# A change to a kernel

A Trainium2 kernel in raw Bass for eight cores. Each change is traced through the code before it is run; then its result is given, and at the end why.

## The inputs

From the reference program:

~~~python
D_MODEL = 1024
BATCH = 16
SEQ = 256
DEPTH = 2
DEC_BATCH = 8
DEC_SEQ = 1024
PAST_LEN = 512
GRID_W = 64
N_MIXERS = 2
N_ATTN_LAYERS = (DEPTH + 1) // 2
N_RET_LAYERS = DEPTH // 2
N_HEADS = 8
N_KV_HEADS = 2
HEAD_DIM = D_MODEL // N_HEADS
GROUP = N_HEADS // N_KV_HEADS
ROPE_BASE = 10000.0
Q_BLOCK = 128
RET_HEADS = 4
RET_DK = D_MODEL // RET_HEADS
RET_DV = D_MODEL // RET_HEADS
RET_CHUNK = 128
D_FF = 4 * D_MODEL
EPS = 1e-6
kernel_name = 'hybrid_flow_gqa_retention_prefix_step'
def setup_inputs(seed: int = 0) -> dict:
    key = jax.random.key(seed)
    ks = jax.random.split(key, 24)
    f32 = jnp.float32
    D = D_MODEL
    qkv_w = (N_HEADS + 2 * N_KV_HEADS) * HEAD_DIM
    ret_w = 2 * RET_HEADS * RET_DK + 2 * RET_HEADS * RET_DV
    gamma = 1.0 - 2.0 ** (-5.0 - jnp.arange(RET_HEADS, dtype=f32))
    base_logit = jnp.log(gamma) - jnp.log1p(-gamma)
    return {
        'x_prompt': jax.random.normal(ks[0], (BATCH, SEQ, D), f32),
        'x_sample': jax.random.normal(ks[1], (DEC_BATCH, DEC_SEQ, D), f32),
        'cache_k': jax.random.normal(ks[2], (DEC_BATCH, N_ATTN_LAYERS, PAST_LEN, N_KV_HEADS, HEAD_DIM), f32),
        'cache_v': jax.random.normal(ks[3], (DEC_BATCH, N_ATTN_LAYERS, PAST_LEN, N_KV_HEADS, HEAD_DIM), f32),
        'state_ret': 2.0 * jax.random.normal(ks[4], (DEC_BATCH, N_RET_LAYERS, 2, RET_HEADS, RET_DK, RET_DV), f32),
        'c': jax.random.normal(ks[5], (DEC_BATCH, D), f32),
        'c_ctx': jax.random.normal(ks[6], (D,), f32),
        'w_mod': 0.5 * D ** -0.5 * jax.random.normal(ks[7], (DEPTH, D, 6 * D), f32),
        'b_mod': 0.02 * jax.random.normal(ks[8], (DEPTH, 6 * D), f32),
        'norm_g': 1.0 + 0.02 * jax.random.normal(ks[9], (DEPTH, 2, D), f32),
        'attn_w_qkv': D ** -0.5 * jax.random.normal(ks[10], (N_ATTN_LAYERS, D, qkv_w), f32),
        'attn_q_norm': 1.0 + 0.02 * jax.random.normal(ks[11], (N_ATTN_LAYERS, HEAD_DIM), f32),
        'attn_k_norm': 1.0 + 0.02 * jax.random.normal(ks[12], (N_ATTN_LAYERS, HEAD_DIM), f32),
        'attn_w_o': D ** -0.5 * jax.random.normal(ks[13], (N_ATTN_LAYERS, N_HEADS * HEAD_DIM, D), f32),
        'ret_w_qkvg': D ** -0.5 * jax.random.normal(ks[14], (N_RET_LAYERS, D, ret_w), f32),
        'ret_decay_logit': base_logit[None, None, :] + 0.1 * jax.random.normal(ks[15], (N_RET_LAYERS, 2, RET_HEADS), f32),
        'ret_gn_w': 1.0 + 0.02 * jax.random.normal(ks[16], (N_RET_LAYERS, RET_HEADS * RET_DV), f32),
        'ret_w_o': (RET_HEADS * RET_DV) ** -0.5 * jax.random.normal(ks[17], (N_RET_LAYERS, RET_HEADS * RET_DV, D), f32),
        'mlp_w1': D ** -0.5 * jax.random.normal(ks[18], (DEPTH, D, D_FF), f32),
        'mlp_w2': D_FF ** -0.5 * jax.random.normal(ks[19], (DEPTH, D_FF, D), f32),
        'final_norm_g': 1.0 + 0.02 * jax.random.normal(ks[20], (D,), f32),
    }
~~~

## The kernel

This version passes the check below. Parts that the changes do not touch are left out, as marked.

~~~python
import numpy as np
from collections import deque
import concourse.bass as bass
import concourse.mybir as mybir
from concourse.bass_utils import run_bass_kernel_spmd
F32 = mybir.dt.float32
BF16 = mybir.dt.bfloat16
AF = mybir.ActivationFunctionType
ALU = mybir.AluOpType
NCORES = 8
D = 1024
NT = 1536
# ... lines 13 to 23 left out
    def of(self, key):
        self.count += self.step
        if self.first:
            assert key not in self.at, (self.name, key)
            self.at[key] = self.count
        else:
            assert self.at[key] == self.count, (self.name, key)
        return self.sem
# ... lines 32 to 35 left out
    def wait_ge(self, signal, key):
        if signal.first:
            return
        value = signal.at[key]
        if self.seen.get(signal.name, 0) < value:
            self.eng.wait_ge(signal.sem, value)
            self.seen[signal.name] = value
class Ring:
    def __init__(self, items):
        self.items = list(items)
# ... lines 46 to 50 left out
class Plan:
# ... lines 52 to 56 left out
        self.free = list(range(NSLOT))
        self.keep = 0
        self.slot = {}
        self.before = {}
        self.held = {}
        self.fill = deque()
        self.small = []
        self.queued = set()
        self.bank = Ring(range(8))
    def add(self, *step):
        self.steps.append(step)
    def prefetch(self):
        while self.pos < min(len(self.stream), self.hold) and len(self.free) > self.keep:
            b = self.stream[self.pos]
            s = self.free.pop(0)
            self.slot[b] = s
            self.before[b] = self.held.get(s)
            self.held[s] = b
            self.add("load", b)
            self.pos += 1
    def ensure(self, b):
        self.prefetch()
        assert b in self.slot, b
    def release(self, b):
        self.free.append(self.slot[b])
        self.prefetch()
    def pops(self, n):
# ... lines 84 to 107 stand in the diff
        self.ensure(b)
        self.queued.add(b)
        self.add("modq", b, gap)
        self.fill.extend([(b, i) for i in range(32)] + [(b, "end")] + [None] * gap)
# ... lines 112 to 121 left out
def make_plan():
    P = Plan()
    add = P.add
    G = {}
    front = [("mod", 0, hb) for hb in (0, 2, 1, 3)]
    mods = [("mod", 0, hb) for hb in range(4, 12)]
# ... lines 128 to 134 left out
    P.stream = front + [("q", b) for b in range(3)] + mods + [("wo", 0), ("wo", 1)] + mlp_blocks(0, extras0) \
        + [("wr", h, i) for h in range(4) for i in range(2)] + [("wro", 0), ("wro", 1)] + mlp_blocks(1, extras1)
    P.hold = 7
# ... lines 138 to 154 left out
    rope = {12: 8, 13: 9, 16: 0, 17: 1, 22: 18, 23: 19}
    later = [2, 3, 4, 5, 6, 7] + list(range(10, 18))
    G["rope"] = [rope[s] for s in sorted(rope)] + later
    extra = {s: [] for s in range(40)}
# ... lines 159 to 162 left out
    extra[15].append(("nstat", 2))
    for t, ss in ((1, (8, 8, 9, 9)), (2, (16, 17, 18, 18))):
        for i, s in enumerate(ss):
            extra[s] += [("nxr", t, (2 * i, 2 * i + 1)), ("nmd", t, (2 * i, 2 * i + 1))]
# ... lines 167 to 173 stand in the diff
    items = []
    short = [dict(h=h, t=2, q0=1024 + p * 256, kcs=[12 + 2 * p, 13 + 2 * p], pair=True, p=p) for p in range(2) for h in range(0, 8, 2)]
    for i, (t, h) in enumerate((t, h) for t in range(2) for h in range(8)):
        items.append(dict(h=h, t=t, q0=t * 512, kcs=list(range(12)), pair=False))
        if (i >= 1 and i % 2) or i == 12:
            if short:
                items.append(short.pop(0))
# ... lines 181 to 187 stand in the diff
    first = {}
    for m, (n, j) in enumerate(micro):
# ... lines 190 to 192 left out
    late = []
    last_f = {}
    def score(m):
        P.pops(2)
        add("S", m, scores.next())
# ... lines 198 to 204 stand in the diff
                last_f[it["h"], it["t"]] = (it["n"], a)
    def part(p, now):
# ... lines 207 to 213 stand in the diff
            qc, i = divmod(x, nk)
            if qc % 2 == 0 and i == 0:
                it["acc", qc // 2] = outs.next()
# ... lines 217 to 226 stand in the diff
            P.ensure(QK_BLOCK(s))
            add("qk0", s, main.next())
            G["qbank", s] = P.steps[-1][2]
# ... lines 230 to 242 stand in the diff
            elif e[0] == "cache":
                P.hold = 10 ** 6
                add("cache")
                P.prefetch()
            elif e[0] == "v":
                P.ensure(("q", 2))
                add(*e)
            elif e[0] == "rebank":
                main.items = [6, 7, 2, 3]
            elif e[0] == "release":
                P.release(e[1])
            elif e[0] == "score":
                score(e[1])
            else:
# ... lines 257 to 267 stand in the diff
        part(i - ahead, i)
    P.drain()
# ... lines 270 to 289 left out
    P.bank.i = 0
# ... lines 291 to 303 left out
        P.bank.items = list(range(7))
# ... lines 305 to 364 left out
        P.keep = 1 if l == 0 else 0
# ... lines 366 to 371 left out
    P.keep = 0
    P.bank.items = [7]
    pair, core, obank, scp, smal, onr, stage = Ring([0, 2]), Ring([6, 7]), Ring([4, 5]), Ring([0, 1]), Ring(range(4)), Ring(range(4)), Ring(range(3))
# ... lines 375 to 379 left out
        for i, (kind, t) in enumerate(order):
# ... lines 381 to 412 left out
    now = {}
    for _, _, e in timed:
# ... lines 415 to 457 left out
def program(nc, table):
    steps, G = make_plan()
    items, micro, first_micro, slot, before = G["items"], G["micro"], G["first"], G["slot"], G["before"]
    def din(name, shape):
        return nc.dram_tensor(name, shape, F32, kind="ExternalInput").ap()
    def dout(name, shape):
        return nc.dram_tensor(name, shape, F32, kind="ExternalOutput").ap()
# ... lines 465 to 468 left out
    d_wmod = din("w_mod", [2, 12, 128, 4096])
    d_wqkv = din("wqkv", [3, 128, 4096]); d_wo = din("wo", [2, 128, 4096])
# ... lines 471 to 477 stand in the diff
    o_ns = dout("ns", [2, 2, 4, 128, 512])
    source = {"mod": lambda l, i: d_wmod[l, i], "q": lambda i: d_wqkv[i], "wo": lambda i: d_wo[i], "w1": lambda l, i: d_w1[l, i],
# ... lines 480 to 482 left out
    wsl = nc.alloc_sbuf_tensor("wsl", [128, NSLOT, 4096], BF16)
    sqr = nc.alloc_sbuf_tensor("sqr", [128, 4, 512], BF16)
    rsr = nc.alloc_sbuf_tensor("rsr", [128, 4, 512], F32)
    tmr = nc.alloc_sbuf_tensor("tmr", [128, 3, 512], F32)
# ... lines 487 to 493 stand in the diff
    bmodt = cst[:, 16:112].rearrange("p (l c) -> p l c", l=2)
    ngt = cst[:, 112:144].rearrange("p (a b c) -> p a b c", a=2, b=2)
# ... lines 496 to 510 left out
    sqsum = nc.alloc_sbuf_tensor("sqsum", [128, 512], F32)
    smallt = nc.alloc_sbuf_tensor("smallt", [128, 4, 24], F32)
    arena = nc.alloc_sbuf_tensor("arena", [128, 74 * 512], BF16)
    ps = nc.alloc_psum_tensor("ps", [128, 8, 512], F32)
    def bf(off, n):
        return arena[:, off // 2: off // 2 + n]
    def f32(off, n):
        return arena[:, off // 2: off // 2 + 2 * n].bitcast(F32)
    def tsl(t):
        return slice(t * 512, (t + 1) * 512)
# ... lines 521 to 524 left out
    tabs = wsl[:, G["tabslot"], :].bitcast(F32)
    cosT, sinT = tabs[:, 0:1024], tabs[:, 1024:2048]
# ... lines 527 to 532 stand in the diff
    t2 = [tmr[:, 2, :], f32(65664 + 2048, 512)]
    ntm = [scr[:, 0:512], scr[:, 512:1024], maskf[:, 0:512], maskf[:, 512:1024], maskf[:, 1024:1536]]
# ... lines 535 to 557 left out
        return wsl[:, slot[b], :].rearrange("p (k n) -> p k n", k=8)
    def w4(b):
# ... lines 560 to 566 stand in the diff
    RCON, RCS, ROWI = (sig(n, 16) for n in ("rconst_in", "rcs_in", "rowi_in"))
    SMIN = [sig(f"state{d}_in", 16) for d in range(2)]
# ... lines 569 to 573 left out
    PMOD, MODD, GS = sig("mod_mm"), sig("mod_bias"), sig("mod_gain")
    RTA, RTD = sig("rtab_act"), sig("rtab_dve")
# ... lines 576 to 582 stand in the diff
    RQK, RT1, RT2, RR0, RROT, RPA = (sig(n) for n in ("r_qk_mm", "r_cos", "r_sin", "r_rot0", "r_rot", "r_qkP"))
    RFB, RVP, RVA, RGP, RGA = (sig(n) for n in ("r_qfb", "r_v_mm", "r_v", "r_g_mm", "r_g"))
# ... lines 585 to 602 left out
    def head_place(i):
        t, h = i // 10, QK_HEAD(i)
        return qT[:, h, tsl(t)] if i % 10 < 8 else kT[:, h, 512 + t * 512:512 + (t + 1) * 512]
    rope_at = {i: n for n, i in enumerate(G["rope"])}
# ... lines 607 to 625 left out
        kind = b[0]
# ... lines 627 to 643 left out
    def exps_read(m):
        n, j = micro[m]
        nk = len(items[n]["kcs"])
# ... lines 647 to 656 left out
    def pe_program():
        pe = Queue(nc.tensor)
        mm, tr = nc.tensor.matmul, nc.tensor.transpose
        back = {}
        small = deque()
        def take(bk):
            if bk in back:
                pe.wait_ge(*back[bk])
        def fill():
            if not small:
                return
            x = small.popleft()
            if x is None:
                return
            b, oc, kc = x
            if oc == 0 and kc == 0:
                pe.wait_ge(SLOT[slot[b]], b)
                take(7)
                back[7] = (MODD, b)
            ins = mm(ps[:, 7, oc * 2:oc * 2 + 2], w8(b)[:, kc, oc * 128:(oc + 1) * 128], scT[:, kc, :], start=kc == 0, stop=kc == 7)
            if oc == 3 and kc == 7:
                ins.then_inc(PMOD.of(b), 1)
        def rhs_ready(l, wn, t):
            for kc in range(8):
                pe.wait_ge(*h_ready(l, wn, t, kc))
        for st in steps:
# ... lines 683 to 690 stand in the diff
            elif kind == "mod":
                b, bk = a
# ... lines 693 to 719 left out
            elif kind == "qk1":
                i, bk = a
                take(bk)
# ... lines 723 to 735 stand in the diff
                pe.wait_ge(SLOT[slot["q", 2]], ("q", 2))
                for c in (2 * v, 2 * v + 1):
# ... lines 738 to 742 left out
            elif kind == "S":
                m, bk = a
                n, j = micro[m]
                it = items[n]
                h, t, kv = it["h"], it["t"], it["h"] // 4
                if it["pair"]:
                    q = qT[:, h:h + 2, it["q0"]:it["q0"] + 256]
                    pe.wait_ge(QKN, q_item(h + 1, 2))
# ... lines 751 to 763 left out
            elif kind == "PV":
                p, banks, ends = a
                n, j = micro[p]
                it = items[n]
                nk, kv = len(it["kcs"]), it["h"] // 4
                for x in range(8 * j, 8 * j + 8):
                    qc, i = divmod(x, nk)
# ... lines 771 to 775 left out
                    p0 = (4 + m) % 12 * 1024 + (i % 2) * 512 + qc * 128
                    pe.wait_ge(AE, m)
                    pe.wait_ge(CONS, "vone")
                    pe.wait_ge(CV0, 0)
                    pe.wait_ge(*val_block(it["kcs"][i]))
                    ins = mm(ps[:, bk, o0:o0 + 129], P24[:, p0:p0 + 128], V[:, it["kcs"][i], kv, 0:129], start=i == 0, stop=i == nk - 1)
                    if i == nk - 1 and qc % 2 == 1:
# ... lines 783 to 792 stand in the diff
                for c in range(2):
                    ins = tr(pb[:, c * 128:(c + 1) * 128], qn[:, n % 2, (2 * a_ + c) * 128:(2 * a_ + c + 1) * 128], identb[:])
                ins.then_inc(ATR.of((n, a_)), 1)
# ... lines 796 to 834 left out
            elif kind == "w1":
                l, g, oc, t, bk, _ = a
# ... lines 837 to 856 left out
            elif kind in ("rk", "rq"):
                h, t, half, pr = a
# ... lines 859 to 868 left out
            elif kind == "rv":
                h, t, half, pr = a
# ... lines 871 to 881 left out
            elif kind == "rg":
                h, t, half, pr = a
# ... lines 884 to 916 left out
            elif kind == "rupP":
                h, s, d, bk, _ = a
# ... lines 919 to 927 left out
            elif kind == "rc0":
                h, c, bk, _ = a
# ... lines 930 to 940 left out
            elif kind == "rc1":
                h, c, u, bk, _ = a
# ... lines 943 to 969 left out
    def act_program():
        act = Queue(nc.scalar)
        def ac(out, in_, func, **kw):
            return nc.scalar.activation(out=out, in_=in_, func=func, **kw)
# ... lines 974 to 981 left out
        for st in steps:
            kind, a = st[0], st[1:]
            if kind == "silu":
                act.wait_ge(CST, 0)
                ac(scT[:], cTt, AF.Silu).then_inc(SILU.of(0), 1)
            elif kind == "nsq":
                t, kcs = a
                for kc in kcs:
                    if sq_ready(0, 0, t, kc)[0] is NSQA:
                        act.wait_ge(XIN[t], 0)
                        ac(hT[:, kc, tsl(t)], xT[:, t, kc, :], AF.Square).then_inc(NSQA.of((0, 0, t, kc)), 1)
            elif kind in ("nstat", "tnst"):
# ... lines 994 to 1004 left out
                ac(rsr[:, ru, cs], ps[:, bk, 0:w], AF.Ln, bias=epsb[:, 0:1], scale=1.0 / D).then_inc(NLN.of(nid), 1)
                act.wait_ge(NLN, nid)
                ac(rsr[:, ru, cs], rsr[:, ru, cs], AF.Exp, scale=-0.5).then_inc(NRS.of(nid), 1)
# ... lines 1008 to 1011 left out
                        act.wait_ge(*xr_ready(t, kc))
                        modulate(0, 0, t, kc, xr_place(t, kc))
# ... lines 1014 to 1021 stand in the diff
                if i >= 4:
                    act.wait_ge(QKO, i - 4)
                ac(sqr[:, i % 4, :], ps[:, bk, :], AF.Square).then_inc(QKS.of(i), 1)
            elif kind == "qk1":
                i, bk = a
                if i % 2:
# ... lines 1028 to 1030 left out
                    if p >= 2:
                        act.wait_ge(QKN, i - 4)
                    ac(rp.rearrange("p (b n) -> p b n", b=2), ps[:, 4:6, :], AF.Ln, bias=epsb[:, 0:1], scale=1.0 / 128).then_inc(QKL.of(p), 1)
                    act.wait_ge(QKL, p)
                    ac(rp, rp, AF.Exp, scale=-0.5).then_inc(QKR.of(p), 1)
            elif kind == "qk2":
                i, bk = a
                if i >= 28:
                    kv = i - 28
                    act.wait_ge(QKN, i)
                    ac(kT[:, kv, 1536:2048], t1c if kv == 0 else ntm[4], AF.Copy).then_inc(KTA.of(kv), 1)
            elif kind == "v":
                v = a[0]
                if v >= 4:
                    act.wait_ge(VD, v)
                    ac(V[:, 4 + 2 * v:6 + 2 * v, :, 0:128], nvst[:, 2 * v - 8:2 * v - 6, :].rearrange("p c (h n) -> p c h n", h=2), AF.Copy).then_inc(VA.of(v), 1)
            elif kind == "S":
                m, bk = a
                u = (4 + m) % 12
# ... lines 1050 to 1056 stand in the diff
                    act.wait_ge(QKN, 29)
                ac(P24[:, u * 1024:(u + 1) * 1024].rearrange("p (b n) -> p b n", b=2), ps[:, bk:bk + 2, :], AF.Exp, scale=128.0 ** -0.5).then_inc(AE.of(m), 1)
            elif kind == "tnsq":
# ... lines 1060 to 1065 left out
                ac(SQ[norm + (part, kc)], xT[:, t, kc, c0:c0 + w], AF.Square).then_inc(NSQA.of(norm + (part, kc)), 1)
# ... lines 1067 to 1074 left out
            elif kind == "w1":
# ... lines 1076 to 1080 left out
                ac(rt[:, u, :], ps[:, bk, :], AF.Relu).then_inc(W1R.of((l, g, oc, t)), 1)
# ... lines 1082 to 1117 left out
            elif kind in ("rk", "rq"):
                h, t, half, pr = a
# ... lines 1120 to 1124 left out
            elif kind == "rv":
                h, t, half, pr = a
# ... lines 1127 to 1132 left out
            elif kind == "rg":
                h, t, half, pr = a
# ... lines 1135 to 1182 left out
    def dve_program():
        dve = Queue(nc.vector)
        def tt(out, in0, in1, op):
            return nc.vector.tensor_tensor(out=out, in0=in0, in1=in1, op=op)
# ... lines 1187 to 1192 left out
        cp = nc.vector.tensor_copy
# ... lines 1194 to 1212 left out
        for st in steps:
# ... lines 1214 to 1217 left out
            elif kind in ("mod", "modfin"):
                b = a[0]
                bk = a[1] if kind == "mod" else 7
                _, l, hb = b
# ... lines 1222 to 1234 left out
            elif kind == "nsq":
                t, kcs = a
                for kc in kcs:
                    if sq_ready(0, 0, t, kc)[0] is NSQD:
                        dve.wait_ge(XIN[t], 0)
                        tt(hT[:, kc, tsl(t)], xT[:, t, kc, :], xT[:, t, kc, :], ALU.mult).then_inc(NSQD.of((0, 0, t, kc)), 1)
            elif kind == "nxr":
                t, kcs = a
                for kc in kcs:
                    if xr_ready(t, kc)[0] is NXD:
# ... lines 1245 to 1247 left out
                        tt(xr_place(t, kc), xT[:, t, kc, :], rsr[:, t + 1, :], ALU.mult).then_inc(NXD.of((0, 0, t, kc)), 1)
# ... lines 1249 to 1252 left out
                        dve.wait_ge(*xr_ready(t, kc))
                        modulate(0, 0, t, kc, xr_place(t, kc))
# ... lines 1255 to 1262 stand in the diff
                gcol = 1 if i % 10 >= 8 else 0
                dve.wait_ge(QKR, i // 2)
# ... lines 1265 to 1268 left out
                else:
                    for kc in range(8):
                        dve.wait_ge(*h_ready(0, 0, 2, kc))
# ... lines 1272 to 1284 stand in the diff
                    tt(head_place(i), t1[n % 2], t2[n % 2], ALU.add).then_inc(QKAD.of(i), 1)
            elif kind == "v":
                v, bk = a
                dve.wait_ge(VP, v)
                if v < 4:
                    cp(V[:, 4 + 2 * v:6 + 2 * v, :, 0:128], ps[:, bk, :].rearrange("p (c h n) -> p c h n", c=2, h=2)).then_inc(VD.of(v), 1)
                else:
                    for kc in range(8):
                        dve.wait_ge(*h_ready(0, 0, 2, kc))
                    cp(nvst[:, 2 * v - 8:2 * v - 6, :], ps[:, bk, :].rearrange("p (c n) -> p c n", c=2)).then_inc(VD.of(v), 1)
            elif kind == "PV":
                p, banks, ends = a
                n, j = micro[p]
                for e in ends:
# ... lines 1299 to 1304 left out
                    nc.vector.reciprocal(rc, ov[:, :, 128]).then_inc(ARC.of((n, e)), 1)
                    dve.wait_ge(ARC, (n, e))
# ... lines 1307 to 1313 stand in the diff
                else:
                    dst = hT[:, it["h"], it["q0"] + e * 256:it["q0"] + (e + 1) * 256]
                dve.wait_ge(ATR, (n, e))
                cp(dst, ps[:, bk, 384:512].bitcast(BF16)).then_inc(AF_.of((n, e)), 1)
# ... lines 1318 to 1328 left out
            elif kind == "tnx":
# ... lines 1330 to 1332 left out
                for kc in (2 * i, 2 * i + 1):
# ... lines 1334 to 1336 left out
                    if norm[0] == "f":
                        stt(x, x, fngt[:, kc:kc + 1], rs, ALU.mult, ALU.mult).then_inc(NXF.of(nid + (kc,)), 1)
# ... lines 1339 to 1383 left out
            elif kind in ("rk", "rq"):
                h, t, half, pr = a
# ... lines 1386 to 1438 left out
            elif kind == "rc3":
# ... lines 1440 to 1444 left out
                tt(gv, ps[:, bk, :].bitcast(BF16)[:, 0:512].rearrange("p (k n) -> p k n", k=2), gv, ALU.mult).then_inc(RGV.of((h, c)), 1)
            elif kind == "rprep":
# ... lines 1447 to 1449 left out
                dve.wait_ge(CST, 0)
                for c in range(4 * i, 4 * i + 4):
                    ts(w4(b)[:, c % 4, :], w4(b)[:, c % 4, :], gnwt[:, c:c + 1], None, ALU.mult).then_inc(ROW.of(c), 1)
    def pool_program():
        pool = Queue(nc.gpsimd)
        def tt(out, in0, in1, op):
            return nc.gpsimd.tensor_tensor(out=out, in0=in0, in1=in1, op=op)
# ... lines 1457 to 1465 stand in the diff
                elif before[b] == "tabs":
                    pool.wait_ge(QKC, G["rope"][-1])
                    pool.wait_ge(QK2, G["rope"][-1])
# ... lines 1469 to 1485 left out
            elif kind == "nsq":
                t, kcs = a
                for kc in kcs:
                    if sq_ready(0, 0, t, kc)[0] is NSQP:
                        pool.wait_ge(XIN[t], 0)
                        tt(hT[:, kc, tsl(t)], xT[:, t, kc, :], xT[:, t, kc, :], ALU.mult).then_inc(NSQP.of((0, 0, t, kc)), 1)
            elif kind == "nxr":
                t, kcs = a
                for kc in kcs:
                    if xr_ready(t, kc)[0] is NXP:
                        if t == 2 and kc >= 5:
                            pool.wait_ge(*h_ready(0, 0, 2, kc - 5))
# ... lines 1498 to 1504 stand in the diff
                if n >= 2:
# ... lines 1506 to 1512 stand in the diff
                    pool.wait_ge(QK2, i)
                    tt(head_place(i), t1[n % 2], t2[n % 2], ALU.add).then_inc(QKAP.of(i), 1)
            elif kind == "tnsq":
                norm, part, kc, u = a
                if summed(norm, part) and 0 < kc < 6:
# ... lines 1518 to 1525 left out
                    tt(sq[5] if kc == 5 else sqsum[:, 0:w], sq[0] if kc == 1 else sqsum[:, 0:w], sq[kc], ALU.add).then_inc(NSA.of(sum_before), 1)
            elif kind == "cache":
                nc.gpsimd.dma_start(out=kT[:, :, 0:512], in_=d_ckT[:, :, :]).then_inc(CK.of(0), 16)
                for kv, s in ((0, CV0), (1, CV1)):
                    nc.gpsimd.dma_start(out=V[:, 0:4, kv, 0:128], in_=d_cv[:, kv * 128:(kv + 1) * 128].rearrange("(c p) n -> p c n", p=128)).then_inc(s.of(0), 16)
            elif kind == "rq":
                h, t, half, pr = a
# ... lines 1533 to 1544 left out
            elif kind == "rc1":
# ... lines 1546 to 1550 left out
                tt(sm[:, 16:18], sm[:, 16:18], mhalf[:], ALU.pow).then_inc(RPO.of((h, c, "rs")), 1)
                nc.gpsimd.tensor_scalar(out=sm[:, 18:20], in0=sm[:, 12:15:2], scalar1=-1.0, scalar2=None, op0=ALU.mult).then_inc(RPO.of((h, c, "neg")), 1)
                pool.wait_ge(RPO, (h, c, "neg"))
                tt(sm[:, 20:22], sm[:, 18:20], sm[:, 16:18], ALU.mult).then_inc(RPO.of((h, c, "shift")), 1)
    def sp_program():
        sp = Queue(nc.sync)
        dma = nc.sync.dma_start
        for st in steps:
            kind, a = st[0], st[1:]
            if kind == "front":
# ... lines 1561 to 1566 stand in the diff
                    sp.wait_ge(QKN, i)
                    dma(out=o_nkT[i - 28], in_=t1c if i == 28 else ntm[4]).then_inc(NKO[i - 28].of(0), 16)
            elif kind == "v":
                if a[0] == 5:
                    sp.wait_ge(VD, 5)
                    dma(out=o_nv.rearrange("(j p) c -> p j c", p=128), in_=nvst).then_inc(NVO.of(0), 16)
            elif kind == "rtab":
                if a[0] == 0:
                    for t in range(3):
                        sp.wait_ge(NST, (0, 1, t))
                    dma(out=rcv, in_=d_rconst[:, :]).then_inc(RCON.of(0), 16)
            elif kind == "rload":
                sp.wait_ge(NKO[0], 0)
                sp.wait_ge(QKN, 29)
                sp.wait_ge(KTA, 1)
                dma(out=f32(67584, 2048), in_=d_rcs[:, :]).then_inc(RCS.of(0), 16)
                dma(out=Rrowi, in_=d_rconst[:, 768:1024]).then_inc(ROWI.of(0), 16)
                for d in range(2):
                    dma(out=RSm[:, d].rearrange("p k n -> p (k n)"), in_=d_sr[d, 0]).then_inc(SMIN[d].of(0), 16)
            elif kind == "rinit":
                h = a[0]
                for d in range(2):
                    sp.wait_ge(RSM, (h - 1, 2, d))
                    sp.wait_ge(RSN, (h - 1, d, 3 if d == 0 else 0))
                    dma(out=RSm[:, d].rearrange("p k n -> p (k n)"), in_=d_sr[d, h]).then_inc(SMIN[d].of(h), 16)
# ... lines 1592 to 1595 left out
            elif kind == "tnx" and a[0][0] == "f":
                norm, part, i = a
                t, c0, w = NPART(part)
                sp.wait_ge(NXF, norm + (part, 2 * i + 1))
                dma(out=o_yT[:, t, 2 * i:2 * i + 2, c0:c0 + w], in_=xT[:, t, 2 * i:2 * i + 2, c0:c0 + w]).then_inc(YO.of((part, i)), 16)
        sp.wait_ge(YO, ((2, 256, 256), 3))
        for kv in range(2):
            sp.wait_ge(NKO[kv], 0)
        sp.wait_ge(NVO, 0)
        for u in range(3):
            sp.wait_ge(NSO[u], G["stored"][u])
# ... lines 1607 to 1617 left out
_CACHE = {}
def _rope_tables():
    n = np.arange(1024)
    rows = (n // 64).astype(np.float64)
    cols = (n % 64).astype(np.float64)
    f32_ = 10000.0 ** (-np.arange(32, dtype=np.float32) / 32).astype(np.float32)
# ... lines 1624 to 1642 stand in the diff
        a = (rows if p < 64 else cols).astype(np.float32) * f64_[p % 64]
        rcs[p, 0:1024] = np.cos(a); rcs[p, 1024:2048] = np.sin(a)
    rconst = np.zeros((128, 1028), np.float32)
    dd = np.arange(-128, 256, dtype=np.float32)[None, :] - np.arange(128, dtype=np.float32)[:, None]
    rconst[:, 0:384] = np.maximum(dd, 0.0)
    rconst[:, 384:768] = np.maximum(-dd, 0.0)
    rconst[:, 768:1024] = np.arange(1, 257, dtype=np.float32)[None, :]
# ... lines 1650 to 1658 stand in the diff
    r = v.reshape(lead + (8, 128))
    r = np.moveaxis(r, -1, 0)
    return np.ascontiguousarray(r)
def kernel(x_prompt, x_sample, cache_k, cache_v, state_ret, c, c_ctx, w_mod, b_mod, norm_g, attn_w_qkv, attn_q_norm,
           attn_k_norm, attn_w_o, ret_w_qkvg, ret_decay_logit, ret_gn_w, ret_w_o, mlp_w1, mlp_w2, final_norm_g):
    f = lambda a: np.ascontiguousarray(np.asarray(a, dtype=np.float32))
    if "nc" not in _CACHE:
# ... lines 1666 to 1688 stand in the diff
        cc = np.stack([c_ctx, c[i]], axis=0)
        cT = np.ascontiguousarray(cc.reshape(2, 8, 128).transpose(2, 1, 0).reshape(128, 16))
        m = dict(shared)
# ... lines 1692 to 1698 stand in the diff
    res = run_bass_kernel_spmd(nc, in_maps, core_ids=list(range(NCORES)))
    rr = res.results
# ... lines 1701 to 1707 stand in the diff
    return (y_prompt.astype(np.float32), y_sample.astype(np.float32), nk.astype(np.float32), nv.astype(np.float32), ns.astype(np.float32))
~~~

## The check

Each version is built for the chip and then run in the instruction-level simulator with its race detector on. The run must end, and the outputs must be finite and agree with the reference within bounds. A version can fail by a data race, a semaphore race, a deadlock, NaN or inf, wrong values, a read of memory that it has not written, or a refusal by the build. The simulator fills memory that was never written with NaN and refuses most reads of bytes that still belong to an earlier tile.

## Change 1, to the kernel above

~~~diff
--- before.py
+++ after.py
@@ -84,24 +84,13 @@
         while n > 0 and (self.fill or self.small):
             if not self.fill:
                 kind, x = self.small.pop(0)
-                if kind == "mod":
-                    self.spread(x, 4)
-                else:
-                    self.add("ropeq")
-                    self.fill.extend([("rot", x), None, None, None, ("rotfin", x), None, None])
+                assert kind == "mod"
+                self.spread(x, 8)
             x = self.fill.popleft()
             n -= 1
             if x is None:
                 continue
-            if x[0] == "rot":
-                self.add("qk3", x[1], 7)
-            elif x[0] == "rotfin":
-                self.add("qk4", x[1], 7)
-                if x[1] == self.last_rope:
-                    self.held[self.tabslot] = "tabs"
-                    self.free.append(self.tabslot)
-                    self.prefetch()
-            elif x[1] == "end":
+            if x[1] == "end":
                 self.add("modfin", x[0])
                 self.release(x[0])
     def spread(self, b, gap=12):
@@ -167,7 +156,7 @@
     extra[8].append(("cache",))
     for i, (s, bk) in enumerate(((9, 7), (9, 1), (14, 7), (18, 7), (30, 2), (31, 3))):
         extra[s].append(("v", i, bk))
-    extra[24].append(("rebank",))
+    extra[19].append(("rebank",))
     extra[24].append(("release", ("q", 0)))
     extra[28].append(("release", ("q", 1)))
     extra[31].append(("release", ("q", 2)))
@@ -181,7 +170,7 @@
     assert not short
     for n, it in enumerate(items):
         it["n"] = n
-        it["soon"] = n + 1 < len(items) and items[n + 1]["pair"]
+        it["before_short"] = n + 1 < len(items) and items[n + 1]["pair"]
     G["items"] = items
     micro = [(it["n"], j) for it in items for j in range(len(it["kcs"]) // 2)]
     G["micro"] = micro
@@ -198,7 +187,9 @@
     def due(n):
         while late and (n == 0 or late[0][0] <= n):
             _, it, a = late.pop(0)
-            add("F", it["n"], a, it["acc", a])
+            fills = 16 if it["before_short"] and a == 1 else 0
+            P.pops(fills)
+            add("F", it["n"], a, it["acc", a], fills)
             if it["pair"]:
                 last_f[it["h"] + a, 2] = (it["n"], a)
             else:
@@ -207,7 +198,6 @@
         n, j = micro[p]
         it = items[n]
         nk = len(it["kcs"])
-        P.pops(2)
         banks = {}
         ends = []
         for x in range(8 * j, 8 * j + 8):
@@ -217,10 +207,13 @@
             banks[qc // 2] = it["acc", qc // 2]
             if i == nk - 1 and qc % 2 == 1:
                 ends.append(qc // 2)
-                late.append((now + (1 if it["soon"] else 2), it, qc // 2))
+                late.append((now + (1 if it["before_short"] and qc == 3 else 2), it, qc // 2))
         add("PV", p, banks, tuple(ends))
-    for i in range(6):
-        extra[26 + i].append(("score", i))
+    for i, s in enumerate((20, 22, 23, 25, 27, 29)):
+        extra[s].append(("score", i))
+    def swap(n):
+        if n < len(G["rope"]):
+            add("qkd", G["rope"][n])
     main = Ring([0, 1, 2, 3, 6])
     for s in range(33):
         if s < 30:
@@ -230,13 +223,16 @@
         if 0 <= s - 1 < 30:
             add("qk1", s - 1, 4 + (s - 1) % 2)
         if s - 1 in rope:
-            add("qk4", rope[s - 1], G["rbank", rope[s - 1]])
+            add("qk4", rope[s - 1])
         if s % 2 and 0 <= s - 3 < 30:
             add("qk2", s - 3, G["qbank", s - 3])
             add("qk2", s - 2, G["qbank", s - 2])
+        if s == 11:
+            swap(0)
+            swap(1)
         if s in rope:
-            G["rbank", rope[s]] = 7
-            add("qk3", rope[s], G["rbank", rope[s]])
+            add("qk3", rope[s])
+            swap(sorted(rope).index(s) + 2)
         for e in extra[s]:
             if e[0] == "nstat":
                 add("nstat", e[1], 7)
@@ -257,11 +253,18 @@
                 add(*e)
     scores.items = [0, 2]
     ahead = 6
-    P.last_rope = later[-1]
-    P.small = [("rot", i) for i in later[:4]]
-    for n, b in enumerate(mods):
-        P.small += [("mod", b)] + [("rot", i) for i in later[4 + 2 * n:6 + 2 * n]]
+    P.small = [("mod", b) for b in mods]
     for i in range(ahead, len(micro) + ahead):
+        n, place = divmod(i - ahead, 5)
+        if place == 1 and n < len(later):
+            add("qk3", later[n])
+            swap(len(rope) + n + 2)
+        if place == 3 and n < len(later):
+            add("qk4", later[n])
+            if n == len(later) - 1:
+                P.held[P.tabslot] = "tabs"
+                P.free.append(P.tabslot)
+                P.prefetch()
         if i < len(micro):
             score(i)
         due(i)
@@ -471,7 +474,7 @@
     d_wr = din("wr", [4, 2, 128, 4096])
     d_wro = din("wro", [2, 128, 4096])
     d_w1 = din("w1", [2, 8, 128, 4096]); d_w2 = din("w2", [2, 8, 128, 4096])
-    d_tab = din("tab", [128, 128]); d_PT = din("PTm", [128, 128])
+    d_tab = din("tab", [128, 128])
     d_rcs = din("rcs", [128, 2048]); d_rconst = din("rconst", [128, 1028])
     o_yT = dout("yT", [128, 3, 8, 512])
     o_nkT = dout("nkT", [2, 128, 512]); o_nv = dout("nv", [512, 256])
@@ -487,7 +490,6 @@
     identf = nc.alloc_sbuf_tensor("identf", [128, 128], F32)
     identb = nc.alloc_sbuf_tensor("identb", [128, 128], BF16)
     onesb = nc.alloc_sbuf_tensor("onesb", [128, 128], BF16)
-    PTb = nc.alloc_sbuf_tensor("PTb", [128, 128], BF16)
     modT = nc.alloc_sbuf_tensor("modT", [128, 2, 48, 2], F32)
     cst = nc.alloc_sbuf_tensor("cst_sb", [128, 170], F32)
     cTt = cst[:, 0:16].rearrange("p (k n) -> p k n", n=2)
@@ -527,6 +529,7 @@
     scr = f32(57472, 2048)
     qn = bf(65664, 1024).rearrange("p (i n) -> p i n", i=2)
     ropetab, t1c = f32(69760, 128), f32(71808, 512)
+    swapped = [bf(73856, 512), sqsum[:, 0:256].bitcast(BF16), sqsum[:, 256:512].bitcast(BF16)]
     maskf = maskt[:].rearrange("p a n -> p (a n)")
     rq = [f32(41088, 1024), f32(41088 + 4096, 1024)]
     t1 = [tmr[:, 0, :], tmr[:, 1, :]]
@@ -560,7 +563,8 @@
         return wsl[:, slot[b], :].rearrange("p (k n) -> p k n", k=4)
     def sig(name, step=1):
         return Signal(nc, name, table, step)
-    CST, PTL, TAB, CK, CV0, CV1 = (sig(n, 16) for n in ("cst_in", "pt_in", "tab_in", "ck_in", "cv0_in", "cv1_in"))
+    CST, TAB, CK, CV0, CV1 = (sig(n, 16) for n in ("cst_in", "tab_in", "ck_in", "cv0_in", "cv1_in"))
+    SWAP = [sig(f"swapped{u}_in", 16) for u in range(3)]
     COST, SINT = sig("cos_table"), sig("sin_table")
     XIN = [sig(f"x{t}_in", 16) for t in range(3)]
     SLOT = [sig(f"slot{s}_in", 16) for s in range(NSLOT)]
@@ -576,7 +580,7 @@
     NSQA, NSQD, NSQP, NSA, NST = sig("sq_act"), sig("sq_dve"), sig("sq_pool"), sig("sq_added"), sig("norm_sum")
     NLN, NRS, NXD, NXP, NMA, NMD, NXF = (sig(n) for n in ("norm_ln", "norm_rs", "norm_x_dve", "norm_x_pool", "norm_h_act", "norm_h_dve", "final_x"))
     QKP, QKS, QKO, QKL, QKR, QKN = (sig(n) for n in ("qk_mm", "qk_sq", "qk_sum", "qk_ln", "qk_rs", "qk_normed"))
-    QKT, QKC, QK2, QKAD, QKAP, KTA = (sig(n) for n in ("qk_rot", "qk_cos", "qk_sin", "qk_roped_dve", "qk_roped_pool", "newk_cast"))
+    QKC, QK2, QKAD, QKAP, KTA = (sig(n) for n in ("qk_cos", "qk_sin", "qk_roped_dve", "qk_roped_pool", "newk_cast"))
     VP, VD, VA = sig("v_mm"), sig("v_dve"), sig("v_act")
     AS, AE, APV, ACC, ARC, AO, ATR, AF_ = (sig(n) for n in ("scores", "exps", "pv_part", "out_acc", "out_recip", "out_scaled", "out_tr", "out_hT"))
     PRP, XD, W1P, W1R, W1S, W2P = (sig(n) for n in ("proj_mm", "resid", "w1_mm", "w1_relu", "w1_sq", "w2_mm"))
@@ -683,8 +687,6 @@
             kind, a = st[0], st[1:]
             if kind == "modq":
                 small.extend([(a[0], oc, kc) for oc in range(4) for kc in range(8)] + [None] * (1 + a[1]))
-            elif kind == "ropeq":
-                small.extend([None] * 7)
             elif kind == "drain":
                 while small:
                     fill()
@@ -723,13 +725,6 @@
                 pe.wait_ge(QKS, i)
                 mm(ps[:, bk, :], onesb[:], sqr[:, i % 4, :], start=True, stop=True).then_inc(QKO.of(i), 1)
                 back[bk] = (QKL, i // 2)
-            elif kind == "qk3":
-                i, bk = a
-                take(bk)
-                pe.wait_ge(PTL, 0)
-                pe.wait_ge(QKN, i)
-                mm(ps[:, bk, :], PTb[:], head_place(i), start=True, stop=True).then_inc(QKT.of(i), 1)
-                back[bk] = (QK2, i)
             elif kind == "v":
                 v, bk = a
                 take(bk)
@@ -783,10 +778,10 @@
                         ins.then_inc(ACC.of((n, qc // 2)), 1)
                     elif x == 8 * j + 7:
                         ins.then_inc(APV.of(p), 1)
-                    if x % 4 == 3:
-                        fill()
             elif kind == "F":
-                n, a_, bk = a
+                n, a_, bk, fills = a
+                for _ in range(fills):
+                    fill()
                 pe.wait_ge(AO, (n, a_))
                 pe.wait_ge(IDB, 0)
                 pb = ps[:, bk, 384:512].bitcast(BF16)
@@ -1014,8 +1009,10 @@
             elif kind == "tables":
                 act.wait_ge(TAB, 0)
                 act.wait_ge(PMOD, ("mod", 0, 3))
-                ac(sinT[0:64].rearrange("p (r c) -> p r c", c=64), ropetab[0:64, 64:80].unsqueeze(2).broadcast_to([64, 16, 64]), AF.Copy)
-                ac(sinT[64:128].rearrange("p (r c) -> p r c", c=64), ropetab[64:128, 64:128].unsqueeze(1).broadcast_to([64, 16, 64]), AF.Copy).then_inc(SINT.of(0), 1)
+                for q0 in (0, 64):
+                    ac(sinT[q0:q0 + 32].rearrange("p (r c) -> p r c", c=64), ropetab[q0:q0 + 32, 64:80].unsqueeze(2).broadcast_to([32, 16, 64]), AF.Copy)
+                    ins = ac(sinT[q0 + 32:q0 + 64].rearrange("p (r c) -> p r c", c=64), ropetab[q0 + 32:q0 + 64, 64:128].unsqueeze(1).broadcast_to([32, 16, 64]), AF.Copy)
+                ins.then_inc(SINT.of(0), 1)
             elif kind == "qk0":
                 i, bk = a
                 act.wait_ge(QKP, i)
@@ -1050,7 +1047,7 @@
                 act.wait_ge(AS, m)
                 if m >= 12:
                     act.wait_ge(*exps_read(m - 12))
-                elif m == 0:
+                elif m == 4:
                     for kc in range(8):
                         act.wait_ge(*h_ready(0, 0, 2, kc))
                 elif m == 8:
@@ -1255,8 +1252,10 @@
             elif kind == "tables":
                 dve.wait_ge(TAB, 0)
                 dve.wait_ge(PMOD, ("mod", 0, 3))
-                cp(cosT[0:64].rearrange("p (r c) -> p r c", c=64), ropetab[0:64, 0:16].unsqueeze(2).broadcast_to([64, 16, 64]))
-                cp(cosT[64:128].rearrange("p (r c) -> p r c", c=64), ropetab[64:128, 0:64].unsqueeze(1).broadcast_to([64, 16, 64])).then_inc(COST.of(0), 1)
+                for q0 in (0, 64):
+                    cp(cosT[q0:q0 + 32].rearrange("p (r c) -> p r c", c=64), ropetab[q0:q0 + 32, 0:16].unsqueeze(2).broadcast_to([32, 16, 64]))
+                    ins = cp(cosT[q0 + 32:q0 + 64].rearrange("p (r c) -> p r c", c=64), ropetab[q0 + 32:q0 + 64, 0:64].unsqueeze(1).broadcast_to([32, 16, 64]))
+                ins.then_inc(COST.of(0), 1)
             elif kind == "qk2":
                 i, bk = a
                 t, h = i // 10, QK_HEAD(i)
@@ -1272,13 +1271,13 @@
                     dst = ntm[4]
                 stt(dst, ps[:, bk, :], qknt[:, gcol:gcol + 1], rq[i // 2 % 2][:, i % 2 * 512:i % 2 * 512 + 512], ALU.mult, ALU.mult).then_inc(QKN.of(i), 1)
             elif kind == "qk4":
-                i, bk = a
+                i = a[0]
                 t, h, n = i // 10, QK_HEAD(i), rope_at[i]
-                dve.wait_ge(QKT, i)
+                dve.wait_ge(SWAP[n % 3], (i, 1))
                 dve.wait_ge(SINT, 0)
                 if n >= 2:
                     dve.wait_ge(*roped(G["rope"][n - 2]))
-                tt(t2[n % 2], ps[:, bk, :], sinT[:, tsl(t)], ALU.mult).then_inc(QK2.of(i), 1)
+                tt(t2[n % 2], swapped[n % 3], sinT[:, tsl(t)], ALU.mult).then_inc(QK2.of(i), 1)
                 if h % 2 == 0:
                     dve.wait_ge(QKC, i)
                     dve.wait_ge(QK2, i)
@@ -1307,7 +1306,7 @@
                     tt(qn[:, n % 2, e * 256:(e + 1) * 256].rearrange("p (c n) -> p c n", c=2), ov[:, :, 0:128],
                        rc.unsqueeze(2).broadcast_to([128, 2, 128]), ALU.mult).then_inc(AO.of((n, e)), 1)
             elif kind == "F":
-                n, e, bk = a
+                n, e, bk, _ = a
                 it = items[n]
                 if it["pair"]:
                     dst = hT[:, it["h"] + e, it["q0"]:it["q0"] + 256]
@@ -1457,9 +1456,7 @@
         sum_before = None
         for st in steps:
             kind, a = st[0], st[1:]
-            if kind == "front":
-                nc.gpsimd.dma_start(out=PTb[:], in_=d_PT[:, :]).then_inc(PTL.of(0), 16)
-            elif kind == "load":
+            if kind == "load":
                 b = a[0]
                 if before[b] == "qf":
                     pool.wait_ge(RC1, (3, 3))
@@ -1498,7 +1495,7 @@
                         pool.wait_ge(NRS, (0, 0, t))
                         tt(xr_place(t, kc), xT[:, t, kc, :], rsr[:, t + 1, :], ALU.mult).then_inc(NXP.of((0, 0, t, kc)), 1)
             elif kind == "qk3":
-                i, bk = a
+                i = a[0]
                 t, n = i // 10, rope_at[i]
                 pool.wait_ge(QKN, i)
                 pool.wait_ge(COST, 0)
@@ -1506,7 +1503,7 @@
                     pool.wait_ge(*roped(G["rope"][n - 2]))
                 tt(t1[n % 2], head_place(i), cosT[:, tsl(t)], ALU.mult).then_inc(QKC.of(i), 1)
             elif kind == "qk4":
-                i, bk = a
+                i = a[0]
                 n = rope_at[i]
                 if QK_HEAD(i) % 2:
                     pool.wait_ge(QKC, i)
@@ -1561,6 +1558,14 @@
                 dma(out=cst[:], in_=d_cst[:, :]).then_inc(CST.of(0), 16)
                 dma(out=xT[:, 0], in_=d_xT[:, 0]).then_inc(XIN[0].of(0), 16)
                 dma(out=ropetab[:], in_=d_tab[:, :]).then_inc(TAB.of(0), 16)
+            elif kind == "qkd":
+                i = a[0]
+                n = rope_at[i]
+                sp.wait_ge(QKN, i)
+                if n >= 3:
+                    sp.wait_ge(QK2, G["rope"][n - 3])
+                for half in range(2):
+                    dma(out=swapped[n % 3][64 * half:64 * half + 64], in_=head_place(i)[64 - 64 * half:128 - 64 * half]).then_inc(SWAP[n % 3].of((i, half)), 16)
             elif kind == "qk2":
                 i, bk = a
                 if i >= 28:
@@ -1624,19 +1629,13 @@
     ang = np.zeros((128, 1024), np.float32)
     for p in range(128):
         fr = f32_[p % 32]
-        ang[p] = (rows if p < 64 else cols).astype(np.float32) * fr
+        ang[p] = (rows if p % 64 < 32 else cols).astype(np.float32) * fr
     tab = np.zeros((128, 128), np.float32)
-    for p0, cols_ in ((0, ang[0:64, 0:1024:64]), (64, ang[64:128, 0:64])):
+    for p0 in (0, 32, 64, 96):
+        cols_ = ang[p0:p0 + 32, 0:1024:64] if p0 % 64 == 0 else ang[p0:p0 + 32, 0:64]
         n_ = cols_.shape[1]
-        tab[p0:p0 + 64, 0:n_] = np.cos(cols_)
-        tab[p0:p0 + 64, 64:64 + n_] = np.sin(cols_)
-    P = np.zeros((128, 128), np.float32)
-    for m in range(128):
-        if m % 64 < 32:
-            P[m, m + 32] = -1.0
-        else:
-            P[m, m - 32] = 1.0
-    PT = np.ascontiguousarray(P.T)
+        tab[p0:p0 + 32, 0:n_] = np.cos(cols_)
+        tab[p0:p0 + 32, 64:64 + n_] = -np.sin(cols_) if p0 < 64 else np.sin(cols_)
     f64_ = 10000.0 ** (-np.arange(64, dtype=np.float32) / 64).astype(np.float32)
     rcs = np.zeros((128, 2048), np.float32)
     for p in range(128):
@@ -1650,9 +1649,12 @@
     pp = np.arange(128, dtype=np.float32)
     rconst[:, 1024] = -(255.0 - pp); rconst[:, 1025] = -(127.0 - pp)
     rconst[:, 1026] = -pp; rconst[:, 1027] = -(128.0 + pp)
-    return tab, PT, rcs, rconst
+    return tab, rcs, rconst
 _DK = np.concatenate([np.arange(0, 64), np.arange(128, 192), np.arange(64, 128), np.arange(192, 256)])
 _IDK = np.argsort(_DK)
+_HD = np.arange(128).reshape(2, 2, 32).transpose(1, 0, 2).reshape(128)
+_IHD = np.argsort(_HD)
+_QKV = np.concatenate([128 * h + _HD for h in range(10)] + [np.arange(1280, 1536)])
 def _pl(v):
     v = np.asarray(v, np.float32)
     lead = v.shape[:-1]
@@ -1666,23 +1668,23 @@
         _CACHE["nc"] = build()
         _CACHE["tabs"] = _rope_tables()
     nc = _CACHE["nc"]
-    tab, PT, rcs, rconst = _CACHE["tabs"]
+    tab, rcs, rconst = _CACHE["tabs"]
     x_prompt = f(x_prompt); x_sample = f(x_sample); cache_k = f(cache_k); cache_v = f(cache_v); state_ret = f(state_ret)
     c = f(c); c_ctx = f(c_ctx)
     wrp = f(ret_w_qkvg)[0].reshape(8, 128, 2, 2, 4, 256)
     wrp = np.stack([wrp[:, :, 0][..., _DK], wrp[:, :, 1]], axis=2)
     shared = {
         "w_mod": f(f(w_mod).reshape(2, 8, 128, 12, 512).transpose(0, 3, 2, 1, 4).reshape(2, 12, 128, 4096)),
-        "wqkv": f(f(attn_w_qkv)[0].reshape(8, 128, 3, 512).transpose(2, 1, 0, 3).reshape(3, 128, 4096)),
+        "wqkv": f(f(attn_w_qkv)[0][:, _QKV].reshape(8, 128, 3, 512).transpose(2, 1, 0, 3).reshape(3, 128, 4096)),
         "wo": f(f(attn_w_o)[0].reshape(8, 128, 2, 512).transpose(2, 1, 0, 3).reshape(2, 128, 4096)),
         "wr": f(wrp.transpose(4, 2, 1, 0, 3, 5).reshape(4, 2, 128, 4096)),
         "wro": f(f(ret_w_o)[0].reshape(2, 4, 128, 1024).transpose(0, 2, 1, 3).reshape(2, 128, 4096)),
         "w1": f(f(mlp_w1).reshape(2, 8, 128, 8, 512).transpose(0, 3, 2, 1, 4).reshape(2, 8, 128, 4096)),
         "w2": f(f(mlp_w2).reshape(2, 8, 4, 128, 1024).transpose(0, 1, 3, 2, 4).reshape(2, 8, 128, 4096)),
-        "tab": tab, "PTm": PT, "rcs": rcs, "rconst": rconst,
+        "tab": tab, "rcs": rcs, "rconst": rconst,
     }
     cst_tail = [f(b_mod).reshape(2, 48, 128).transpose(2, 0, 1).reshape(128, 96), _pl(norm_g).reshape(128, 32), _pl(final_norm_g).reshape(128, 8),
-                np.stack([f(attn_q_norm)[0], f(attn_k_norm)[0]], axis=1), np.broadcast_to(f(ret_decay_logit)[0].reshape(1, 8), (128, 8)),
+                np.stack([f(attn_q_norm)[0][_HD], f(attn_k_norm)[0][_HD]], axis=1), np.broadcast_to(f(ret_decay_logit)[0].reshape(1, 8), (128, 8)),
                 _pl(f(ret_gn_w)[0]).reshape(128, 8)]
     in_maps = []
     for i in range(NCORES):
@@ -1692,7 +1694,7 @@
         xc = np.concatenate([x_sample[i], x_prompt[2 * i:2 * i + 2].reshape(512, D)], axis=0)
         m.update({
             "xin": np.ascontiguousarray(xc.T.reshape(8, 128, 3, 512).transpose(1, 2, 0, 3)),
-            "ckT": np.ascontiguousarray(cache_k[i, 0].transpose(2, 1, 0)), "cv": np.ascontiguousarray(cache_v[i, 0].reshape(512, 256)),
+            "ckT": np.ascontiguousarray(cache_k[i, 0][..., _HD].transpose(2, 1, 0)), "cv": np.ascontiguousarray(cache_v[i, 0].reshape(512, 256)),
             "sr": np.ascontiguousarray(state_ret[i, 0][:, :, _DK, :].reshape(2, 4, 2, 128, 256).transpose(0, 1, 3, 2, 4).reshape(2, 4, 128, 512)), "cst": np.ascontiguousarray(np.concatenate([cT] + cst_tail, axis=1)),
         })
         in_maps.append(m)
@@ -1701,7 +1703,7 @@
     ys = [r["yT"].transpose(2, 0, 1, 3).reshape(D, NT).T for r in rr]
     y_prompt = np.concatenate([y[1024:].reshape(2, 256, D) for y in ys], axis=0)
     y_sample = np.stack([y[:1024] for y in ys], axis=0)
-    nk = np.concatenate([r["nkT"].transpose(2, 0, 1).reshape(2, 1, 256, 2, 128) for r in rr], axis=0)
+    nk = np.concatenate([r["nkT"].transpose(2, 0, 1).reshape(2, 1, 256, 2, 128)[..., _IHD] for r in rr], axis=0)
     nv = np.concatenate([r["nv"].reshape(2, 1, 256, 2, 128) for r in rr], axis=0)
     ns = np.concatenate([r["ns"].reshape(2, 2, 4, 128, 2, 256).transpose(0, 1, 2, 4, 3, 5).reshape(2, 1, 2, 4, 256, 256)[..., _IDK, :] for r in rr],
                         axis=0)
~~~

### Trace

1. Hunks in order:
- `pops`/small: rope steps leave the fill queue, and mods spread with gap 8.
- `rebank` moves from s=24 to s=19, changing the banks of `qk0`.
- `soon` becomes `before_short`; `due` pops 16 fills before F; `part` no longer pops.
- Scores 0..5 move from s=26..31 to s=20,22,23,25,27,29. `swap` adds `qkd` steps.
- qk3/qk4 lose their bank. Later ropes come at part places 1 and 3 of every five.
- PTb, PTm, PTL, QKT and the PE qk3 leave. `swapped` (arena 73856 and two halves of `sqsum`) and SWAP[3] arrive.
- PE fills move from PV to F.
- Table builds go by 32 partitions; ACT's S wait moves from m==0 to m==4.
- DVE qk4 reads `swapped`; SP gets two DMAs per `qkd`.
- Host: `_HD` permutation of q, k, norms and cache k; sine signs; `_IHD` on nk.

2. Does the rotation stay right? `_HD` orders a head as [0-31, 64-95, 32-63, 96-127]. New partition p<64 holds each half's first 32, and its partner 32 columns away in the old order sits 64 away in the new one. The DMA copies `head_place(i)[64 - 64*half : 128 - 64*half]` to `[64*half : 64*half+64]`, so halves swap. The sine is `-np.sin` for p0<64. Rows serve `p % 64 < 32`, as in the table builds. Cache k, w_qkv and the norm weights carry `_HD`, and nk is undone by `_IHD`. The arithmetic holds.

3. Are the new operands legal? Table pieces start at 0, 32, 64, 96 and span 32 partitions. The DMA is bf16 to bf16, so no cast on the SP queue. `tt(t2[n % 2], swapped[n % 3], sinT[:, tsl(t)])` has both inputs starting at partition 0. Nothing is refused here.

4. Can SWAP's two DMAs on one semaphore deceive a wait? `dve.wait_ge(SWAP[n % 3], (i, 1))` asks for 32 more than the previous use of that ring place, so the full count of both copies. The next DMAs on the place wait `QK2` of rope n-3, whose DVE instruction itself waited for the full count. The Trainium skill's DMA page says only a full count means landed data, and full it is. The in-place add over `head_place(i)` waits QK2, hence the copies' reads are finished.

5. Does SP block in a cycle? rope = [8,9,0,1,18,19,2,...]. swap(0), swap(1) at s=11 follow qk2(8), qk2(9) of that pass. s=12: swap(2), item 0. s=13: swap(3), item 1, waiting QK2(8), from qk4(8) earlier in that pass. s=16: swap(4), item 18, waits QKN(18) from s=21; SP just stalls, since item 1's copies precede it. s=22: swap(6) waits QK2(1), from s=18. Late n=0 gives swap(8) waiting QK2(19); n=13 lands at places 66 and 68 of 104 micros. SP itself makes no cycle.

6. Do scores precede their ropes? m=0 at s=20 uses head 0, roped at s=17; m=2 at s=23 uses key item 8, roped at s=13; m=4 at s=27 uses key item 18, roped at s=23. Late: head 2 is first scored at i=13, after its qk4 at i=9.

7. Does S write P24 slots too early? `u = (4+m) % 12`, 2048 bytes a slot. P24's base is in left-out lines; the waits fit a base of 41088, where slots 0-3 are `rq` (guarded at m==8 by QKN 29) and slots 8-11 are `scr` at 57472 (now guarded at m==4, u=8). Slots 4-7 would then lie in 49280..57472. No printed line contradicts this.

8. Do the `swapped` bytes collide? t1c ends at 73856 and the arena at 75776; the new buffer ends at 74880. The `rcs` load covers 67584..75776, but it already covers part of `qn` and t2[1], live in the same phase; the placing of its step is left out. `sqsum` is used by Pool in `tnsq`, for norms whose inputs depend on the attention and so on every QK2.

9. What banks does `qk0` take around the moved rebank? `main = Ring([0, 1, 2, 3, 6])` stands just before the loop, and `main.next()` is called only in `add("qk0", s, main.next())`. Items 15..19 get 0,1,2,3,6, as 19 mod 5 = 4. At s=19 the extras run after qk0(19), so `main.items = [6, 7, 2, 3]` after exactly 20 calls. The body of `next` is left out, but an index kept modulo the length is 0 after 20 calls, and a running count taken modulo 4 is 20 mod 4 = 0 as well. Either gives item 20 bank 6, the bank item 19 has just received.

10. Does the earlier version meet the same thing? There the switch comes after 25 calls. A running count gives 25 mod 4 = 1, so item 25 goes to bank 7 while item 24 holds 6; then 26→2, 27→3, 28→6. Bank 2's item 22 and bank 3's item 23 had their qk2 at s=25. That works. A wrapped index would give 6 there and break, so the running count is the reading that fits a passing version; for the new one both agree on 6.

11. What does bank 6 need before item 20 may write it? Item 19's product is read by ACT (`ac(sqr[...], ps[:, bk, :], AF.Square)`) and by DVE in qk2 (`stt(dst, ps[:, bk, :], ...)`, incrementing `QKN.of(i)`), added at s=21. So a correct bank release for qk0 is QKN(19). PE's qk0 lines are left out; the `take`/`back` scheme, used in the printed `fill` and `qk1`, points to that wait.

12. Can QKN(19) come while PE waits at qk0(20)? DVE's qk2(19) has `dve.wait_ge(QKR, i // 2)`, QKR of pair 9. ACT makes it in qk1(19), by the Exp that follows the Ln over `ps[:, 4:6, :]`, and that Ln needs PE's statistics product with `QKO.of(19)`. That product is step `qk1` of 19, added at s=20 by `if 0 <= s - 1 < 30`, which stands after the `if s < 30` holding qk0(20). PE's own order is therefore qk0(20), then qk1(19). The Trainium skill's tensor page has matmuls start and complete in program order; a wait ahead of qk0(20) holds back qk1(19). PE waits DVE, DVE waits ACT, ACT waits PE. The circle is closed on every schedule.

13. Without that take, qk0(20) would instead overwrite bank 6 before DVE reads item 19, a race. The helper and the earlier version's safe bank reuse make that the less likely form.

14. Remaining places. `F` gains a fourth field, unpacked as `n, a_, bk, fills` on PE and `n, e, bk, _` on DVE. F's 16 fills precede `pe.wait_ge(AO, ...)`, and plan pops match PE fills one for one there; `score` keeps its pops(2), with its fills in left-out lines. Later v groups at s=30 and 31 take banks 2 and 3 after the last qk0.

15. Weighing: the swap path and host permutation look sound. The collision of items 19 and 20 in bank 6 is met at s=20, on every schedule, before any output. The forecast is a deadlock, with a bank race as the alternative if the unseen qk0 lines release the bank otherwise.

Verdict before the run: it deadlocks (chance of passing: 9 in 100).

### Result

The version deadlocked.

~~~text
DeadlockException: Deadlock detected!
simulate(): machine quiescent with 5 timeline(s) still parked — deadlock:
  Core 0: DVE waits for ACT, ACT waits for PE, PE waits for DVE.
  Core 0: DVE is stuck at I-10862 (EventSemaphore, just before kernel.py:1189): qk_rs (Sem153) is 9 and must be >= 10. ACT I-9083 (Activation, kernel.py:968) would add 1, but comes 6 instructions after I-9077, where ACT is stuck; 5 more instructions would add to it.
  Core 0: ACT is stuck at I-9077 (EventSemaphore, just before kernel.py:968): qk_mm (Sem149) is 20 and must be >= 21. PE I-554 (Matmult, kernel.py:719) would add 1, but comes 16 instructions after I-538, where PE is stuck; 9 more instructions would add to it.
  Core 0: PE is stuck at I-538 (EventSemaphore, just before kernel.py:719): qk_normed (Sem154) is 18 and must be >= 20. DVE I-10863 (TensorScalarPtr, kernel.py:1189) would add 1, but comes 1 instruction after I-10862, where DVE is stuck; 11 more instructions would add to it.
  Core 0: SP is stuck at I-14257 (EventSemaphore, just before kernel.py:1568): qk_normed (Sem154) is 18 and must be >= 19. DVE I-10863 (TensorScalarPtr, kernel.py:1189) would add 1, but comes 1 instruction after I-10862, where DVE is stuck; 11 more instructions would add to it.
  Core 0: PL is stuck at I-13659 (EventSemaphore, just before kernel.py:1455): qk_normed (Sem154) is 18 and must be >= 19. DVE I-10863 (TensorScalarPtr, kernel.py:1189) would add 1, but comes 1 instruction after I-10862, where DVE is stuck; 11 more instructions would add to it.
~~~

## Trying a fix

Steps 9 to 12 found it: PE waits for `qk_normed` 20, item 19; DVE for `qk_rs` 10, pair 9; ACT for `qk_mm` 21, item 20. Items 20 and 21 take free banks 7 and 2. Item 29 then holds 2, so groups 4 and 5 swap banks.

~~~diff
--- before.py
+++ after.py
@@ -155,5 +155,5 @@
             extra[s] += [("nxr", t, (2 * i, 2 * i + 1)), ("nmd", t, (2 * i, 2 * i + 1))]
     extra[8].append(("cache",))
-    for i, (s, bk) in enumerate(((9, 7), (9, 1), (14, 7), (18, 7), (30, 2), (31, 3))):
+    for i, (s, bk) in enumerate(((9, 7), (9, 1), (14, 7), (18, 7), (30, 3), (31, 2))):
         extra[s].append(("v", i, bk))
     extra[19].append(("rebank",))
@@ -245,5 +245,5 @@
                 add(*e)
             elif e[0] == "rebank":
-                main.items = [6, 7, 2, 3]
+                main.items = [7, 2, 3, 6]
             elif e[0] == "release":
                 P.release(e[1])
~~~

Items 20 to 23 take 7, 2, 3, 6, whose last users are value group 3 and items 17, 18, 19, each with its reader planned earlier. Later reuse is four items apart, which suffices. Group 4 follows item 26 in bank 3; group 5 follows `qk2` of item 29 in bank 2. The main risk is an arena or score race that the early deadlock hid. Chance of passing: 77 in 100.

The patched version passed the check.

The run confirms the new bank order together with the swapped value groups; the swap alone was not tested, and the patched version was not run on a chip. The fault is cured. Change 1 stays whole, and the early `rebank` stays at s=19. Given up is a little freedom: value group 5 in bank 2 now likely waits for item 29's reader, where bank 3 would have held item 27. Within the four listed banks only item 20 must take 7 or 2; banks 0 and 1 rest on a left-out score ring.

## Why change 1 failed

The deciding rule comes from the code's step order: a bank may be handed out again only if its last reader needs no step queued behind the new use. Before the change the switch came after 25 calls, so, by step 10's reading of `next`, item 25 moved on to bank 7. The same rule binds value group 4: in bank 2 it would likely wait for `qk2` of item 29, which DVE runs after that group's own copy. The Trainium skill's page on debugging hangs lists unsatisfiable waits as a cause, so a chip would hang too (not run).

The trace in hindsight. Steps 9 to 12 decided it. Steps 11 and 12 rested on left-out PE lines for `qk0`, and steps 9 and 10 on the unseen body of `next`; the message shows that PE does wait for item 19's release, so the overwrite race of step 13 does not occur. Step 12 reaches ACT through the statistics product of item 19, while ACT is in fact parked earlier, at the Square of item 20; the circle has the same three engines. Step 7's base for P24 remains a guess, though the patched version passed with the same lines.

To carry over. When a step that replaces a ring's bank list is moved, recompute the call count at the switch and compare each bank then handed out with those whose last reader is not yet planned, the one just given among them. Where two agree, check whether the release of that bank needs a step queued behind the new use, on the waiting engine or on one that needs the new use's result. After reordering the list, repeat the check for every later step that names one of its banks outright.
